# A change to a kernel

A Trainium2 kernel in raw Bass. Each change is traced through the code before it is run; then its result is given, and at the end why.

## The inputs

From the reference program:

~~~python
D_MODEL = 1024
BATCH = 1
SEQ = 256
DEPTH = 2
CHUNK = 64
N_A_LAYERS = DEPTH // 2
N_B_LAYERS = DEPTH - N_A_LAYERS
HEAD_DIM = 64
MIX_WIDTH = D_MODEL
MEM_HEADS = 4
MEM_WIDTH = MEM_HEADS * HEAD_DIM
MIXER_WIDTH = MIX_WIDTH - MEM_WIDTH
POOL_WINDOWS = (2, 4, 8, 16)
POOL_GROUPS = len(POOL_WINDOWS)
POOL_GROUP_WIDTH = MIXER_WIDTH // POOL_GROUPS
ATTN_HEADS = MIXER_WIDTH // HEAD_DIM
KV_HEADS = 4
GQA_GROUP = ATTN_HEADS // KV_HEADS
WINDOW = 128
WINDOW_CHUNKS = WINDOW // CHUNK
ROT_DIM = HEAD_DIM // 4
ROPE_THETA = 500000.0
D_FF = ((8 * D_MODEL // 3 + 127) // 128) * 128
N_MEM = 256
EPS = 1e-6
NEG_INF = -1e30
kernel_name = 'hybrid_pool_swa_sink_yoco_encoder'
_drawn_inputs = setup_inputs
def setup_inputs(seed: int = 0) -> dict:
    key = jax.random.key(seed)
    ks = jax.random.split(key, 26)
    def nrm(k, shape, fan_in):
        return jax.random.normal(k, shape, jnp.float32) * (fan_in ** -0.5)
    def gain(k, shape):
        return 1.0 + 0.05 * jax.random.normal(k, shape, jnp.float32)
    start = jax.random.randint(ks[2], (BATCH, 1), 0, 4096, dtype=jnp.int32) * CHUNK
    positions = (start + jnp.arange(SEQ, dtype=jnp.int32)[None, :]).astype(jnp.int32)
    return {
        'x': jax.random.normal(ks[0], (BATCH, SEQ, D_MODEL), jnp.float32),
        'mem': jax.random.normal(ks[1], (BATCH, N_MEM, D_MODEL), jnp.float32),
        'positions': positions,
        'ffn1_norm': gain(ks[3], (DEPTH, D_MODEL)),
        'ffn1_w_gate_up': nrm(ks[4], (DEPTH, D_MODEL, 2 * D_FF), D_MODEL),
        'ffn1_w_down': nrm(ks[5], (DEPTH, D_FF, D_MODEL), D_FF),
        'mix_norm': gain(ks[6], (DEPTH, D_MODEL)),
        'w_in': nrm(ks[7], (DEPTH, D_MODEL, MIX_WIDTH), D_MODEL),
        'w_out': nrm(ks[8], (DEPTH, MIX_WIDTH, D_MODEL), MIX_WIDTH),
        'pool_w': nrm(ks[9], (N_A_LAYERS, POOL_GROUPS, POOL_GROUP_WIDTH, POOL_GROUP_WIDTH), POOL_GROUP_WIDTH),
        'pool_scale': gain(ks[10], (N_A_LAYERS, MIXER_WIDTH)),
        'attn_q_norm': gain(ks[11], (N_B_LAYERS, HEAD_DIM)),
        'attn_sinks': 0.5 * jax.random.normal(ks[12], (N_B_LAYERS, ATTN_HEADS), jnp.float32),
        'kv_norm': gain(ks[13], (D_MODEL,)),
        'w_kv': nrm(ks[14], (D_MODEL, 2 * KV_HEADS * HEAD_DIM), D_MODEL),
        'k_norm': gain(ks[15], (HEAD_DIM,)),
        'mem_norm': gain(ks[16], (DEPTH, D_MODEL)),
        'w_mem_kv': nrm(ks[17], (DEPTH, D_MODEL, 2 * MEM_WIDTH), D_MODEL),
        'mem_q_norm': gain(ks[18], (DEPTH, HEAD_DIM)),
        'mem_k_norm': gain(ks[19], (DEPTH, HEAD_DIM)),
        'ffn2_norm': gain(ks[20], (DEPTH, D_MODEL)),
        'ffn2_w_gate_up': nrm(ks[21], (DEPTH, D_MODEL, 2 * D_FF), D_MODEL),
        'ffn2_w_down': nrm(ks[22], (DEPTH, D_FF, D_MODEL), D_FF),
    }
def setup_inputs(seed=0):
    import zlib
    import numpy as np
    out = dict(_drawn_inputs(seed))
    spreads = {}
    factors = {'attn_q_norm': 8.0,
     'attn_sinks': 8.0,
     'kv_norm': 7.912,
     'k_norm': 8.0,
     'mem_norm': 8.0,
     'mem_q_norm': 8.0,
     'mem_k_norm': 8.0}
    for name, (base, spread) in spreads.items():
        noise = np.random.default_rng([zlib.crc32(name.encode()), seed]).standard_normal(out[name].shape)
        drawn = base * np.exp(spread * noise) if base else spread * noise
        out[name] = __import__('jax').numpy.asarray(drawn.astype(out[name].dtype))
    for name, factor in factors.items():
        out[name] = (out[name] * factor).astype(out[name].dtype)
    return out
~~~

## The kernel

This version passes the check below. Parts that the changes do not touch are left out, as marked.

~~~python
from contextlib import ExitStack
import numpy as np
import concourse.bass as bass
from concourse import mybir
F32 = mybir.dt.float32
F32R = mybir.dt.float32r
I32 = mybir.dt.int32
ALU = mybir.AluOpType
ACT = mybir.ActivationFunctionType
AX = mybir.AxisListType
P = 128
D = 1024
S = 256
NT = S // P
KC = D // P
FF = ((8 * D // 3 + 127) // 128) * 128
FB = 256
STEPS = FF // FB
HD = 64
MIXER = 768
# ... lines 21 to 26 left out
GC = GW // 2
# ... lines 28 to 37 left out
SUM_BANK = 0
GU_BANK = 4
TR_BANK = 6
FIRST_BANKS = ((SUM_BANK, SUM_BANK + 1), (SUM_BANK + 2, SUM_BANK + 3))
RS_BANK = SUM_BANK + 1
# ... lines 43 to 83 left out
GAINS = 9
FIRST_GAINS = 2
WEIGHT_GAIN = {"mkv0": 2, "mkv1": 3}
SPLIT_GAIN = {"H0": 0, "H45": 1, "H2": 4, "H7": 5, "H3": 6, "H8": 7, "K45": 8}
SUMS = ["H0", "M", "H2", "H3", "H45", "H7", "H8"]
TURNS = ["H0", "M", "H2", "Y0", "H3", "H45", "H7", "Y1", "H8"]
SCALES = ["H0", "H2", "H3", "K45", "H45", "H7", "H8"]
SPLITS = ["H0", "M", "H2", "Y0", "H3", "K45", "H45", "H7", "Y1", "H8"]
SPLIT_INTO = {"M": "side", "Y0": "y", "Y1": "y", "K45": "y"}
STEP_OF = {"H0": 0, "H2": 1, "H3": 2, "H45": 3, "H7": 4, "H8": 5}
# ... lines 94 to 96 left out
HEADTS = [("mq0", 7, 1), ("mk0", 6, 0), ("k1", 6, 2), ("mk1", 1, 3)]
QUERIES = [(0, 0), (0, 1), (1, 0), (1, 1)]
QUERY_BANK = (6, 7, 1, 3)
ROUNDS = [("mem", 0, 0, MEMH, 2 * P), ("mem", 1, 0, MEMH, 2 * P),
          ("band", 0, 0, 8, P), ("band", 1, 0, 8, P), ("band", 0, 8, 4, P), ("mem", 0, 0, MEMH, 2 * P),
          ("band", 1, 8, 4, P), ("mem", 1, 0, MEMH, 2 * P)]
LAYER_ROUNDS = [(0, 2), (2, 8)]
Z_ORDER = [(0, 1), (0, 0), (1, 0), (1, 1)]
POOL_PAIRS = (3, 0, 1, 2)
ROUND_BANK = (6, 4, 4, 6, 4, 6, 4, 6)
TURN_BANK = {("H0", 0, 1): 0, ("H0", 1, 1): 2, ("Y0", 0, 0): 0, ("Y0", 0, 1): 1, ("Y0", 1, 0): 2, ("Y0", 1, 1): 3,
          ("Y1", 0, 0): 0, ("Y1", 0, 1): 3, ("Y1", 1, 0): 2, ("Y1", 1, 1): 7}
SMALL_LOADS = 23
SOFT = 1024
def shape_constants():
    ident = np.eye(P, dtype=np.float32)
    t = np.arange(S)
    band = np.zeros((S, GROUPS, S), np.float32)
    inv_count = np.zeros((S, GROUPS), np.float32)
    for g, w in enumerate(WINDOWS):
        count = np.minimum(t + 1, w)
        inside = (t[:, None] <= t[None, :]) & (t[:, None] > t[None, :] - w)
# ... lines 119 to 123 left out
    return {
        "c_ident": ident,
        "c_band0": np.ascontiguousarray(band[0:P]),
        "c_band1": np.ascontiguousarray(band[P:S, :, P:S]),
# ... lines 128 to 130 left out
def encoder_kernel(nc, a, out):
    with ExitStack() as ctx:
        def sb(name, shape, dt=F32):
            return ctx.enter_context(nc.sbuf_tensor(name, shape, dt))
        def sem(name):
            return ctx.enter_context(nc.semaphore(name))
        ps = ctx.enter_context(nc.psum_tensor("ps", [P, 8, 512], F32))
# ... lines 138 to 144 left out
        both = sb("mainT", [P, KC, 2, S], F32R)
        tr_hi = {n: sb(f"{n}T_hi", [P, KC, S], F32R) for n in ("side", "y")}
        tr_lo = {n: sb(f"{n}T_lo", [P, KC, S], F32R) for n in ("side", "y")}
        tr_hi["main"], tr_lo["main"] = both[:, :, 0, :], both[:, :, 1, :]
        zp_hi, zp_lo = (x["y"][:, :, :].rearrange("p k t -> p (k t)")[:, 0:NT * MIXER].rearrange("p (t d) -> p t d", t=NT)
                        for x in (tr_hi, tr_lo))
        gate_up_f = sb("gate_up_f", [P, 2, 2, S])
# ... lines 152 to 160 left out
        kT = sb("kT", [P, KVH, S])
        mkT = sb("mkT", [P, MEMH // 2, S])
        mqT = sb("mqT", [P, MEMH // 2, S])
# ... lines 164 to 168 left out
        qT = shared[:, 0:8 * S].rearrange("p (n t) -> p n t", n=8)
        probs = sb("probs", [P, 2, SOFT])
        pT = sb("pT", [P, 2, SOFT])
        gain_rows = [pT[0:FIRST_GAINS * KC, 0, 0:P], pT[0:(GAINS - FIRST_GAINS) * KC, 0, P:2 * P]]
        squares = probs[:, 1, :]
        rs_rows = pT[:, 1, 0:S]
        pooledT = [kv_sb[0:GC, :, :].rearrange("p t n -> p (t n)").rearrange("p (c t) -> p c t", c=8),
                   kT[0:GC, :, :].rearrange("p h t -> p (h t)").rearrange("p (c t) -> p c t", c=8)]
        ident = sb("ident", [P, P])
# ... lines 178 to 201 left out
        gain_col = sb("gain_col", [P, GAINS * KC])
# ... lines 203 to 209 left out
        first_landed = [sem(f"first_landed{k}") for k in range(KC)]
# ... lines 211 to 223 left out
        turned = [[sem(f"turned{t}{b}") for b in range(2)] for t in range(NT)]
        scaled = [[sem(f"scaled{t}{b}") for b in range(2)] for t in range(NT)]
        split_hi = [[sem(f"split_hi{t}{b}") for b in range(2)] for t in range(NT)]
        split_lo = [[sem(f"split_lo{t}{b}") for b in range(2)] for t in range(NT)]
# ... lines 228 to 230 left out
        parts_copied = sem("parts_copied")
        gate_summed = sem("gate_summed")
        up_summed = sem("up_summed")
        gate_ready = sem("gate_ready")
        rs_turned = sem("rs_turned")
        rs_ready = sem("rs_ready")
        actT_hi_ready = sem("actT_hi_ready")
# ... lines 238 to 243 stand in the diff
        mkv_ready = sem("mkv_ready")
        kv_done = sem("kv_done")
        kv_ready = sem("kv_ready")
        mixed_ready = sem("mixed_ready")
        warm_ready = sem("warm_ready")
        ones_ready = sem("ones_ready")
        z_done = sem("z_done")
# ... lines 251 to 288 left out
        def sum_of(eng, r, t, b):
            name = SUM_STAGES[r]
            if name.startswith("ffn"):
                if (t, b) == (1, 1):
                    all_used(eng, UNIT[name, "end"])
                else:
                    eng.wait_ge(sum_done, SUM_BASE[r] + 2 * t + b + 1)
            elif t == 0:
                eng.wait_ge(sum_done, SUM_BASE[r] + b + 1)
            else:
                all_used(eng, column_units(name, b)[1])
        def half(w, b):
            return w[:, 2 * b:2 * b + 2, :]
        def split_no(name):
            return SPLITS.index(name) + 1
        def turn_no(name):
            return TURNS.index("H45" if name == "K45" else name) + 1
        def scale_no(name, t, b):
            return SCALES.index(name) + 1 - (b == 0)
        def first_half(part):
            return slice(2 * part, 2 * part + 2)
# ... lines 310 to 312 left out
        def first_gain(k):
            g = SPLIT_GAIN["H0"] * KC + k
            return gain_col[:, g:g + 1]
        def scaled_view(t, b):
            return z[:, t, b * 512:(b + 1) * 512].rearrange("p (k t) -> p k t", k=4)
# ... lines 318 to 331 left out
        def turn_bank(name, t, b):
            return TURN_BANK.get((name, t, b), SUM_BANK + 2 * t + b)
        def turned_view(name, t, b):
            return ps[:, turn_bank(name, t, b), :].rearrange("p (k t) -> p k t", k=4)
# ... lines 336 to 367 left out
        def _(sp):
# ... lines 369 to 445 left out
            for t, b in ((0, 0), (0, 1), (1, 0)):
                sp.wait_ge(h_ready[t][b], 6)
                sp.dma_start(out_dram[:, t, b * 512:(b + 1) * 512],
                             h[:, t, b * 512:(b + 1) * 512]).then_inc(out_landed, 16)
            for e in range(2):
                sp.wait_ge(h_ready[1][1], 6 + e)
                cols = slice(512 + e * 256, 512 + (e + 1) * 256)
                sp.dma_start(out_dram[:, 1, cols], h[:, 1, cols]).then_inc(out_landed, 16)
            sp.wait_ge(out_landed, 16 * (2 * NT + 1))
        @block.gpsimd
        def _(pool):
            step = [0]
            def link(ins):
                step[0] += 1
                ins.then_inc(pool_step, 1)
# ... lines 461 to 468 left out
            def head_roots(entry):
                name, t = (entry, None) if isinstance(entry, str) else entry
                x = HEADNORMS.index(name)
                cols = slice(0, 8) if t is None else slice(8 * t, 8 * t + 8)
# ... lines 473 to 511 left out
            for name, first, n in GAIN_ROWS[1:]:
                src = a[name].rearrange("l (k p) -> (l k) p", p=P) if n == 2 else a[name].rearrange("(k p) -> k p", p=P)
                row = (first - FIRST_GAINS) * KC
                pool.dma_start(gain_rows[1][row:row + n * KC, :], src).then_inc(gains_landed[1], 16)
# ... lines 516 to 537 left out
            row_roots("H8")
        @block.scalar
        def _(act):
            def high(stage, unit, j, halves=(0, 1), turn=0):
                s, c = unit
                landings = 32 if s == UNIT["ffn0", 1][0] else 0
                for b in halves:
# ... lines 545 to 547 left out
                    if stage not in WEIGHT_GAIN:
                        ins = nc.scalar.copy(half(w_hi[s], b), half(w_raw[s], b))
                    else:
                        for kk in (2 * b, 2 * b + 1):
                            g = WEIGHT_GAIN[stage] * KC + 4 * j + kk
                            ins = nc.scalar.activation(w_hi[s][:, kk, :], w_raw[s][:, kk, :], ACT.Copy,
                                                       scale=gain_col[:, g:g + 1])
                    ins.then_inc(hi_ready[s], 1)
            def high_first(k):
                s, _ = FIRST_UNIT[k // 4]
                act.wait_ge(first_landed[k], 16)
                nc.scalar.copy(w_hi[s][:, k % 4, :], w_raw[s][:, k % 4, :]).then_inc(hi_ready[s] if k % 2 else first_hi, 1)
            def high_unit(name, m, halves=(0, 1)):
                high(name, UNIT[name, m], unit_part(name, m)[1], halves)
            def row_sum(name, t):
# ... lines 563 to 570 left out
                else:
                    act.wait_ge(h_ready[t][0], STEP_OF[name])
                    act.wait_ge(h_ready[t][1], STEP_OF[name])
                if c > 0:
                    act.wait_ge(row_summed, c)
                nc.scalar.activation(squares, src[:, t, :], ACT.Square,
                                     accum_out=row_ss[:, c:c + 1]).then_inc(row_summed, 1)
            def split(name, t, b):
                if name in SCALES:
                    act.wait_ge(scaled[t][b], scale_no(name, t, b))
                    src = scaled_view(t, b)
                else:
                    act.wait_ge(turned[t][b], turn_no(name))
# ... lines 584 to 589 stand in the diff
                elif isinstance(c, int) and (f, c) == (0, 0):
                    all_used(act, FIRST_UNIT[1])
                else:
                    s, used = UNIT[f"ffn{f}", "gate"][1]
                    act.wait_ge(weights_used[s], (used + c) * 2 + 2)
                if not isinstance(c, int) or c > 0:
                    act.wait_ge(actT_lo_ready, f * STEPS + c)
                nc.scalar.copy(gate_up_f[:, :, fb, :],
                               ps[:, GU_BANK + 2 * fb:GU_BANK + 2 * fb + 2, S:2 * S]).then_inc(parts_copied, 1)
# ... lines 599 to 601 left out
            def scale_rows(f):
                act.wait_ge(rs_turned, f + 1)
                nc.scalar.copy(rs_rows, ps[:, RS_BANK, 0:S]).then_inc(rs_ready, 1)
            def actT_high(f, c):
# ... lines 606 to 609 left out
                nc.scalar.copy(actT_hi[:, :, :, :].rearrange("p c t n -> p (c t n)"),
                               act_f[:, :, :].rearrange("p c n -> p (c n)")).then_inc(actT_hi_ready, 1)
            def split_first(part):
                act.wait_ge(first_scaled, part + 1)
                nc.scalar.copy(tr_hi["main"][:, first_half(part), 0:P], scaled_view(0, 0)[:, first_half(part), :]).then_inc(
                    first_x_hi[0] if part == 0 else split_hi[0][0], 1)
            def split_gained(part):
                if part == 0:
                    act.wait_ge(first_turned[1], 1)
                else:
                    act.wait_ge(turned[1][0], turn_no("H0"))
                for kk in range(2):
                    k = 2 * part + kk
                    ins = nc.scalar.activation(tr_hi["main"][:, k, P:S], first_turned_view(1, part)[:, kk, :], ACT.Copy,
                                               scale=first_gain(k))
                ins.then_inc(first_x_hi[1] if part == 0 else split_hi[1][0], 1)
            def ffn(f, norm, after, behind=None):
# ... lines 627 to 629 left out
                def first_step():
                    if f == 0:
# ... lines 632 to 635 left out
                        nc.scalar.copy(gain_col[:, FIRST_GAINS * KC:GAINS * KC],
                                       ps[:, RS_BANK, S:S + (GAINS - FIRST_GAINS) * KC]).then_inc(gains_ready, 1)
# ... lines 638 to 695 left out
            def head_copy(y):
# ... lines 697 to 705 left out
                nc.scalar.activation(dst[:, :, :].rearrange("p n t -> p (n t)"), src, ACT.Copy,
                                     scale=head_gain_col[:, g:g + 1]).then_inc(headT_ready, 1)
            def query_copy(n, t):
# ... lines 709 to 712 left out
                if n == 0:
                    ins = nc.scalar.activation(dst, src, ACT.Copy, scale=head_gain_col[:, 4:5])
                else:
                    nc.scalar.activation(dst[:, 0:2, :], src[:, 0:2, :], ACT.Copy, scale=head_gain_col[:, 4:5])
                    ins = nc.scalar.activation(dst[:, 2:4, :], src[:, 2:4, :], ACT.Copy, scale=head_gain_col[:, 5:6])
                ins.then_inc(qT_ready, 1)
            def z_copy(l, n, t):
# ... lines 720 to 724 left out
                scale, src, cols = row_scale(norm, t), ps[:, z_bank(l, t, n), :], slice(n * 512, (n + 1) * 512)
                if l == 0 and n == 0:
                    ins = nc.scalar.activation(zp_hi[:, t, cols], src, ACT.Copy, scale=scale)
                elif l == 0:
                    nc.scalar.activation(z[:, t, MIXER:D], src[:, MIXER - 512:512], ACT.Copy, scale=scale)
                    ins = nc.scalar.activation(zp_hi[:, t, 512:MIXER], src[:, 0:MIXER - 512], ACT.Copy, scale=scale)
                else:
                    ins = nc.scalar.activation(z[:, t, cols], src, ACT.Copy, scale=scale)
                ins.then_inc(z_ready, 1)
# ... lines 734 to 742 left out
            def exponentials(r):
# ... lines 744 to 750 left out
                for n, w, q, head in slots(r):
                    ins = nc.scalar.activation(probs_view(r)[:, n, :], score_view(r)[:, w, q, :], ACT.Exp,
                                               bias=neg_max[:, r % 2, n:n + 1], scale=scale_view(r)[:, head:head + 1],
                                               accum_out=den[:, r % 2, n:n + 1])
                    if q == nh // 2 - 1:
                        ins.then_inc(probs_ready, 1)
            act.dma_start(ident[:, :], a["c_ident"]).then_inc(ident_landed, 16)
# ... lines 758 to 761 left out
            nc.scalar.copy(gain_col[:, 0:FIRST_GAINS * KC], ps[:, TR_BANK, 0:FIRST_GAINS * KC]).then_inc(gains_ready, 1)
# ... lines 763 to 773 left out
            for k in range(4, KC):
# ... lines 775 to 784 left out
                split(after, 0, 0)
                high_unit(name, 1)
                split(after, 1, 0)
                row_sum(after, 0)
                split(after, 0, 1)
                row_sum(after, 1)
                split(after, 1, 1)
            def attention_split_out(name, after):
# ... lines 793 to 799 stand in the diff
                row_sum(after, 1)
                split(after, 1, 1)
            ffn(0, "H0", "H2")
            high_unit("z0b", 0)
            high_unit("z0b", 1)
            high_unit("z0a", 0)
            z_copy(0, 1, 0)
            high_unit("z0a", 1)
# ... lines 808 to 816 left out
            for i, c in enumerate(POOL_PAIRS):
                act.wait_ge(pooled_done, i + 1)
                pair = ps[0:GC, SUM_BANK + i, :].rearrange("p (c t n) -> p c t n", c=2, t=NT)
                for t in range(NT):
                    nc.scalar.copy(pooledT[t][:, 2 * c:2 * c + 2, :], pair[:, :, t, :]).then_inc(pooled_ready, 1)
# ... lines 822 to 836 left out
            for t in range(NT):
                product_done(act, t, kv_done, 1, UNIT["kv", 1])
                act.wait_ge(row_scaled, row_scaled_no("H45", t))
                nc.scalar.activation(kv_sb[:, t, :], ps[:, KV_BANK + t, :], ACT.Copy,
                                     scale=row_scale("H45", t)).then_inc(kv_ready, 1)
# ... lines 842 to 861 left out
            split("Y1", 0, 0)
            high_unit("out1", 1)
            query_copy(1, 0)
            split("Y1", 1, 0)
# ... lines 866 to 872 left out
            split("Y1", 0, 1)
# ... lines 874 to 877 left out
            attention_split_out("ffn3", "H8")
            ffn(3, "H8", None)
        @block.vector
        def _(dve):
            step_count = [0]
            def link(ins):
                step_count[0] += 1
                ins.then_inc(dve_step, 1)
                dve.wait_ge(dve_step, step_count[0])
            def low(stage, unit, j, halves=(0, 1), turn=0):
                s, c = unit
                for b in halves:
                    dve.wait_ge(hi_ready[s], (c + turn) * 2 + (b + 1))
                    if stage not in WEIGHT_GAIN:
                        ins = nc.vector.tensor_tensor(half(w_lo[s], b), half(w_raw[s], b), half(w_hi[s], b).bitcast(F32),
                                                      ALU.subtract)
                    else:
                        for kk in (2 * b, 2 * b + 1):
                            g = WEIGHT_GAIN[stage] * KC + 4 * j + kk
                            ins = nc.vector.scalar_tensor_tensor(
                                out=w_lo[s][:, kk, :], in0=w_raw[s][:, kk, :], scalar=gain_col[:, g:g + 1],
                                in1=w_hi[s][:, kk, :].bitcast(F32), op0=ALU.mult, op1=ALU.subtract)
                    ins.then_inc(lo_ready[s], 1)
            def low_first(k):
# ... lines 902 to 906 left out
                nc.vector.tensor_tensor(w_lo[s][:, k % 4, :], w_raw[s][:, k % 4, :], w_hi[s][:, k % 4, :].bitcast(F32),
                                        ALU.subtract).then_inc(lo_ready[s] if k % 2 else first_lo, 1)
            def low_unit(name, m, halves=(0, 1)):
                low(name, UNIT[name, m], unit_part(name, m)[1], halves)
            def scale(name, t, b):
                g = SPLIT_GAIN[name] * KC + 4 * b
                dve.wait_ge(turned[t][b], turn_no(name))
                if name == "H45":
                    dve.wait_ge(split_lo[t][b], split_no("K45"))
                    dve.wait_ge(split_hi[t][b], split_no("K45"))
                nc.vector.tensor_tensor(scaled_view(t, b), turned_view(name, t, b),
                                        gain_col[:, g:g + 4].unsqueeze(2).to_broadcast([P, 4, P]),
                                        ALU.mult).then_inc(scaled[t][b], 1)
            def split(name, t, b):
                dest = SPLIT_INTO.get(name, "main")
                hi = tr_hi[dest][:, 4 * b:4 * b + 4, t * P:(t + 1) * P]
                lo = tr_lo[dest][:, 4 * b:4 * b + 4, t * P:(t + 1) * P]
# ... lines 924 to 929 stand in the diff
                else:
                    dve.wait_ge(turned[0][0], turn_no("H0"))
                g = SPLIT_GAIN["H0"] * KC + 2 * part
                nc.vector.tensor_tensor(scaled_view(0, 0)[:, first_half(part), :], first_turned_view(0, part),
                                        gain_col[:, g:g + 2].unsqueeze(2).to_broadcast([P, 2, P]),
                                        ALU.mult).then_inc(first_scaled, 1)
            def split_first(part):
                if part == 0:
                    dve.wait_ge(first_x_hi[0], 1)
                else:
                    dve.wait_ge(split_hi[0][0], split_no("H0"))
                nc.vector.tensor_tensor(tr_lo["main"][:, first_half(part), 0:P], scaled_view(0, 0)[:, first_half(part), :],
                                        tr_hi["main"][:, first_half(part), 0:P].bitcast(F32), ALU.subtract).then_inc(
                    first_x_lo[0] if part == 0 else split_lo[0][0], 1)
            def split_gained(part):
                if part == 0:
                    dve.wait_ge(first_x_hi[1], 1)
                else:
                    dve.wait_ge(split_hi[1][0], split_no("H0"))
                for kk in range(2):
                    k = 2 * part + kk
                    ins = nc.vector.scalar_tensor_tensor(
                        out=tr_lo["main"][:, k, P:S], in0=first_turned_view(1, part)[:, kk, :], scalar=first_gain(k),
                        in1=tr_hi["main"][:, k, P:S].bitcast(F32), op0=ALU.mult, op1=ALU.subtract)
                ins.then_inc(first_x_lo[1] if part == 0 else split_lo[1][0], 1)
            def scaled_split(name, t, b):
                scale(name, t, b)
                split(name, t, b)
            def adds(f, c, fb):
# ... lines 959 to 961 left out
                nc.vector.tensor_tensor(silu_g[:, fb, :], ps[:, bank, 0:S], silu_g[:, fb, :],
                                        ALU.add).then_inc(gate_summed, 1)
                nc.vector.tensor_tensor(act_f[:, fb, :], ps[:, bank + 1, 0:S], act_f[:, fb, :],
                                        ALU.add).then_inc(up_summed, 1)
            def gate_scale(f, c, fb):
# ... lines 967 to 969 left out
                nc.vector.tensor_tensor(silu_g[:, fb, :], silu_g[:, fb, :], rs_rows, ALU.mult).then_inc(gate_ready, 1)
# ... lines 971 to 973 left out
            def gated(f, c, fb):
                dve.wait_ge(silu_ready, (f * STEPS + c) * 2 + (fb + 1))
                nc.vector.scalar_tensor_tensor(out=act_f[:, fb, :], in0=act_f[:, fb, :], scalar=0.5,
                                               in1=silu_g[:, fb, :], op0=ALU.mult, op1=ALU.mult).then_inc(act_ready, 1)
            def act_low(dst, e):
                dve.wait_ge(actT_hi_ready, e + 1)
                hi = actT_hi if dst is actT_lo else endT_hi
                nc.vector.tensor_tensor(dst[:, :, :, :].rearrange("p c t n -> p (c t n)"),
                                        act_f[:, :, :].rearrange("p c n -> p (c n)"),
                                        hi[:, :, :, :].rearrange("p c t n -> p (c t n)").bitcast(F32),
                                        ALU.subtract).then_inc(actT_lo_ready, 1)
            def residual(r, norm, t, b):
                sum_of(dve, r, t, b)
                weight = 1.0
                if norm is not None:
                    dve.wait_ge(row_scaled, row_scaled_no(norm, t))
                    weight = row_scale(norm, t)
                part = h[:, t, b * 512:(b + 1) * 512]
                nc.vector.scalar_tensor_tensor(out=part, in0=ps[:, SUM_BANK + 2 * t + b, :], scalar=weight, in1=part,
                                               op0=ALU.mult, op1=ALU.add).then_inc(h_ready[t][b], 1)
            def ffn(f, norm, after, behind=None):
# ... lines 995 to 1047 left out
                if after is None:
                    residual(r, norm, 0, 0)
                    part = h[:, 1, 512:1024]
                    nc.vector.scalar_tensor_tensor(out=part, in0=ps[:, SUM_BANK + 3, :], scalar=row_scale(norm, 1),
                                                   in1=part, op0=ALU.mult, op1=ALU.add).then_inc(last_added, 1)
# ... lines 1053 to 1055 left out
                    for e in range(2):
                        dve.wait_ge(last_done, e + 1)
                        part = h[:, 1, 512 + e * 256:512 + (e + 1) * 256]
                        nc.vector.scalar_tensor_tensor(out=part, in0=ps[:, GU_BANK + e, 0:256],
                                                       scalar=row_scale(norm, 1), in1=part,
                                                       op0=ALU.mult, op1=ALU.add).then_inc(h_ready[1][1], 1)
# ... lines 1062 to 1077 left out
            def kv_copy(dst, done, ready, base, name, norm, bank, t):
                product_done(dve, t, done, base // NT + 1, UNIT[name, 1])
                dve.wait_ge(row_scaled, row_scaled_no(norm, t))
                nc.vector.tensor_scalar(dst[:, t, :], ps[:, bank + t, :], row_scale(norm, t), None,
                                        ALU.mult).then_inc(ready, 1)
            def head_sums(name):
# ... lines 1084 to 1088 left out
                nc.vector.tensor_reduce(head_ss[:, HEADNORMS.index(name), 0:n], sq, AX.X, ALU.add).then_inc(head_summed, 1)
# ... lines 1090 to 1107 left out
            def query_turn(n, t):
# ... lines 1109 to 1112 left out
                turn_pairs(v, 8, slice(t, t + 1), rot["q"]).then_inc(q_ready, 1)
            def query_sums(n, t):
# ... lines 1115 to 1117 left out
                nc.vector.tensor_reduce(head_ss[:, x, 8 * t:8 * t + 8], head_scratch.rearrange("p (n d) -> p n d", d=HD),
                                        AX.X, ALU.add).then_inc(head_summed, 1)
            def gained_tables():
                dve.wait_ge(rope_ready, 1)
                for first, i in ((0, 0), (8, 1)):
                    for place, (table, half_no) in enumerate(((6, 0), (7, 1), (6, 1), (7, 0))):
                        g = rot_gain[:, i, half_no * RH:(half_no + 1) * RH].unsqueeze(1).to_broadcast([P, NT, RH])
                        ins = nc.vector.tensor_tensor(rope[:, first + place, :, :], rope[:, table, :, :], g, ALU.mult)
                link(ins)
            def rope_tables():
# ... lines 1128 to 1132 left out
                link(nc.vector.tensor_tensor(ang, posf.unsqueeze(2).to_broadcast([P, NT, RH]),
                                             inv_freq[:, :].unsqueeze(1).to_broadcast([P, NT, RH]), ALU.mult))
                link(nc.vector.tensor_scalar(whole, ang, 1.0 / (4096 * 2 * np.pi), MAGIC, ALU.mult, ALU.add))
                link(nc.vector.tensor_scalar(whole, whole, -MAGIC, 4096.0, ALU.add, ALU.mult))
                def less(turns, q):
                    link(nc.vector.scalar_tensor_tensor(out=ang, in0=turns, scalar=-q, in1=ang, op0=ALU.mult, op1=ALU.add))
                less(whole, q1)
                less(whole, q2)
                link(nc.vector.tensor_scalar(part, ang, 1.0 / (2 * np.pi), MAGIC, ALU.mult, ALU.add))
                link(nc.vector.tensor_scalar(part, part, -MAGIC, None, ALU.add))
# ... lines 1143 to 1147 left out
                link(nc.vector.tensor_scalar(part, to_sin, -1.0, None, ALU.mult))
                link(nc.vector.tensor_tensor(to_cos, part, to_sin, ALU.min))
                nc.vector.tensor_scalar(to_cos, to_cos, float(np.pi / 2), None, ALU.add).then_inc(angle_ready, 1)
            def maxima(r):
# ... lines 1152 to 1161 left out
                if kind == "band":
                    s = by_half(sinks[:, h0:h0 + nh])
                    link(nc.vector.tensor_tensor(slot_order(mx), slot_order(mx), scale_of, ALU.mult))
                    link(nc.vector.tensor_tensor(slot_order(mx), slot_order(mx), s, ALU.max))
                    nc.vector.tensor_tensor(slot_order(sink_p[:, r % 2, 0:nh]), s, slot_order(mx), ALU.subtract)
                    nc.vector.tensor_scalar(neg, mx, -1.0, None, ALU.mult).then_inc(max_ready, 1)
                else:
                    nc.vector.scalar_tensor_tensor(out=slot_order(neg), in0=slot_order(mx), scalar=-1.0, in1=scale_of,
                                                   op0=ALU.mult, op1=ALU.mult).then_inc(max_ready, 1)
            def probs_copy(r):
# ... lines 1172 to 1181 left out
                if kind == "band":
                    link(nc.vector.tensor_tensor(dn, dn, sink_p[:, r % 2, 0:nh], ALU.add))
                link(nc.vector.reciprocal(dn, dn))
            def output(r):
# ... lines 1186 to 1188 left out
                nc.vector.tensor_tensor(
                    ycat[:, t, base:base + nh * HD].rearrange("p (q w d) -> p q w d", w=2, d=HD),
                    ps[:, ROUND_BANK[r], 0:nh * HD].rearrange("p (q w d) -> p q w d", w=2, d=HD),
                    den[:, r % 2, 0:nh].rearrange("p (w q) -> p q w", w=2).unsqueeze(3).to_broadcast([P, nh // 2, 2, HD]),
                    ALU.mult).then_inc(o_ready, 1)
            def pool_split_out(name, after):
                r = SUM_STAGES.index("out0")
                low_unit(name, 0, (0,))
                residual(r, None, 0, 0)
                low_unit(name, 0, (1,))
                scale(after, 0, 0)
                residual(r, None, 1, 0)
                split(after, 0, 0)
                low_unit(name, 1, (0,))
                scale(after, 1, 0)
                residual(r, None, 0, 1)
                split(after, 1, 0)
                scale(after, 0, 1)
                low_unit(name, 1, (1,))
                residual(r, None, 1, 1)
                split(after, 0, 1)
                scaled_split(after, 1, 1)
            def attention_split_out(name, after):
                r = SUM_STAGES.index("out1")
                output(7)
                low_unit(name, 0, (0,))
                residual(r, None, 0, 0)
                split("Y1", 1, 1)
# ... lines 1217 to 1226 stand in the diff
                scaled_split(after, 1, 1)
                low_unit(name, 1, (1,))
            dve.wait_ge(gains_ready, 1)
            scale_first(0)
            split_gained(0)
            split_first(0)
            low_first(0)
            low_first(1)
# ... lines 1235 to 1237 left out
            scale("H0", 0, 1)
            low_first(2)
            scale("H0", 1, 1)
# ... lines 1241 to 1248 left out
            def pool_output(t):
                for g in range(GROUPS):
                    dve.wait_ge(pool_y_done, t + 1)
                    nc.vector.scalar_tensor_tensor(
                        out=ycat[:, t, g * GW:(g + 1) * GW],
                        in0=ps[:, SUM_BANK + 2 * t + g // 2, (g % 2) * GW:(g % 2 + 1) * GW],
                        scalar=inv_count[:, t, g:g + 1], in1=pool_scale[:, g * GW:(g + 1) * GW],
                        op0=ALU.mult, op1=ALU.mult).then_inc(pool_y_ready, 1)
            def pool_low(n, t):
                cols = slice(0, 512) if n == 0 else slice(512, MIXER)
                dve.wait_ge(row_scaled, row_scaled_no("H2", t))
                dve.wait_ge(z_ready, Z_ORDER.index((0, n)) * NT + t + 1)
                nc.vector.scalar_tensor_tensor(out=zp_lo[:, t, cols], in0=ps[:, z_bank(0, t, n), 0:cols.stop - cols.start],
                                               scalar=row_scale("H2", t), in1=zp_hi[:, t, cols].bitcast(F32),
                                               op0=ALU.mult, op1=ALU.subtract).then_inc(pool_lo_ready, 1)
# ... lines 1264 to 1297 left out
            scale("H45", 0, 0)
            scale("H45", 1, 0)
# ... lines 1300 to 1303 left out
            scale("H45", 0, 1)
            scale("H45", 1, 1)
# ... lines 1306 to 1309 left out
            def keys():
# ... lines 1311 to 1316 left out
                link(turn_pairs(head_view("k1"), 0, slice(0, NT), rot["k1"]))
                for t in range(NT):
                    ins = nc.vector.tensor_copy(twice_keys[:, t, :, :, :],
                                                head_view("k1")[:, t, :, :].unsqueeze(2).to_broadcast([P, KVH, 2, HD]))
                ins.then_inc(head_ready, 1)
# ... lines 1322 to 1329 left out
            mkv1 = (mkv_sb, mkv_done, mkv_ready, NT, "mkv1", "M", SUM_BANK)
# ... lines 1331 to 1345 left out
            split("Y1", 0, 0)
# ... lines 1347 to 1352 left out
            split("Y1", 1, 0)
# ... lines 1354 to 1360 left out
            split("Y1", 0, 1)
# ... lines 1362 to 1367 left out
            attention_split_out("ffn3", "H8")
            ffn(3, "H8", None)
        @block.tensor
        def _(pe):
            def turn(name, src, t, b):
                for k in range(4):
                    c = (4 * b + k) * P
                    mm = pe.transpose(ps[:, turn_bank(name, t, b), k * P:(k + 1) * P], src[:, t, c:c + P], ident[:, :])
                mm.then_inc(turned[t][b], 1)
            def turn_first(t, part):
                pe.wait_ge(first_x_landed[t] if part == 0 else x_landed[t][0], 16)
                for kk in range(2):
                    k = 2 * part + kk
                    mm = pe.transpose(first_turned_view(t, part)[:, kk, :], h[:, t, k * P:(k + 1) * P], ident[:, :])
                mm.then_inc(first_turned[t] if part == 0 else turned[t][0], 1)
            def turn_h(name, t, b):
                if name == "H0":
                    pe.wait_ge(x_landed[t][b], 16)
# ... lines 1386 to 1391 stand in the diff
                elif (t, b) == (0, 1):
                    pe.wait_ge(rs_ready, 1)
                    pe.wait_ge(gains_ready, 2)
                turn("M", ycat, t, b)
            def turn_scales(f, norm):
                pe.wait_ge(row_scaled, row_scaled_no(norm, NT - 1))
                for t in range(NT):
                    mm = pe.transpose(ps[:, RS_BANK, t * P:(t + 1) * P], row_scale(norm, t).to_broadcast([P, P]), ident[:, :])
# ... lines 1400 to 1402 left out
            def long_product(units, k, fb, j, tokens=slice(0, S), start=False, stop=False):
                cols = slice(j * FB + fb * P, j * FB + (fb + 1) * P)
                return pe.matmul(gate_sums(fb, j)[:, :, tokens], w_hi[units[k // 4][0]][:, k % 4, cols],
                                 both[:, k, :, tokens], start=start, stop=stop)
            def short_product(units, k, fb, j, tokens=slice(0, S)):
                cols = slice(j * FB + fb * P, j * FB + (fb + 1) * P)
                return pe.matmul(gate_sums(fb, j)[:, 0, tokens], w_lo[units[k // 4][0]][:, k % 4, cols],
                                 both[:, k, 0, tokens], start=False, stop=False)
            def gate_products(units, k, fb, tile, start, stop):
                tokens = slice(0, S) if tile is None else slice(tile * P, (tile + 1) * P)
# ... lines 1413 to 1423 left out
            def first_high(k, blocks):
                s, _ = FIRST_UNIT[k // 4]
                if blocks[0] == 0:
                    for t in range(NT):
                        if k == 0:
                            pe.wait_ge(first_x_lo[t], 1)
                        elif k in (2, 4):
                            pe.wait_ge(split_lo[t][k // 4], split_no("H0"))
# ... lines 1432 to 1435 left out
                for fb in blocks:
                    for j in range(2):
                        cols = slice(j * FB + fb * P, j * FB + (fb + 1) * P)
                        pe.matmul(ps[:, GU_BANK + 2 * fb + j, :], w_hi[s][:, k % 4, cols],
                                  both[:, k, :, :].rearrange("p c t -> p (c t)"), start=k == 0, stop=False)
            def first_low(k, blocks):
# ... lines 1442 to 1447 left out
                for fb in blocks:
                    for j in range(2):
                        cols = slice(j * FB + fb * P, j * FB + (fb + 1) * P)
                        mm = pe.matmul(ps[:, GU_BANK + 2 * fb + j, 0:S], w_lo[s][:, k % 4, cols], both[:, k, 0, :],
                                       start=False, stop=k == KC - 1)
                if blocks[-1] == 1 and k % 2 == 1:
                    mm.then_inc(weights_used[s], 1)
                if blocks == (0,) and k == KC - 1:
# ... lines 1456 to 1459 left out
            def first_step():
# ... lines 1461 to 1471 left out
                for fb in range(2):
                    for k in range(5, KC):
                        first_piece(k, (fb,))
                pe.wait_ge(gains_landed[1], 16 * (len(GAIN_ROWS) - 1))
                pe.transpose(ps[:, RS_BANK, S:S + (GAINS - FIRST_GAINS) * KC], gain_rows[1],
                             ident[0:(GAINS - FIRST_GAINS) * KC, 0:(GAINS - FIRST_GAINS) * KC]).then_inc(gains_turned, 1)
# ... lines 1478 to 1482 left out
            def product(units, turn, t, dst, src, split_name, wait_src, hook=None, chunks=range(KC)):
                for k in chunks:
# ... lines 1485 to 1488 left out
                    if wait_src and kk == 0:
                        pe.wait_ge(split_lo[t][k // 4], split_no(split_name))
# ... lines 1491 to 1507 left out
            def ffn(f, norm, after, first_hook=None):
# ... lines 1509 to 1549 left out
                def first_gate_up(hook):
# ... lines 1551 to 1554 left out
                    for t in range(NT):
                        pe.wait_ge(split_lo[t][0], split_no(norm))
# ... lines 1557 to 1567 left out
                    for t in range(NT):
                        pe.wait_ge(split_lo[t][1], split_no(norm))
# ... lines 1570 to 1607 left out
                def last_halves():
                    s, _ = UNIT[name, "end"]
                    for e in range(2):
                        cols = slice(e * 256, (e + 1) * 256)
# ... lines 1612 to 1626 left out
                if f == 0:
                    for t in range(NT):
                        for b in range(2):
                            pe.wait_ge(split_lo[t][b], split_no("M"))
# ... lines 1631 to 1677 left out
            def scores(r):
# ... lines 1679 to 1683 left out
                for q in range(nh // 2):
# ... lines 1685 to 1693 left out
                    for w in range(2):
                        rows = slice(w * HD, (w + 1) * HD)
# ... lines 1696 to 1705 left out
                    for to, qs, ks in pair:
                        pe.matmul(to[CHUNK:P, :], qs[:, P + CHUNK:S], ks[:, P:S], start=True, stop=True)
# ... lines 1708 to 1711 left out
            def turn_probs(r):
                kind, t, h0, nh, width = ROUNDS[r]
                blocks = nh * width // P // 2
                for b in range(2):
                    pe.wait_ge(probs_ready, 2 * r + b + 1)
                    for j in range(blocks):
                        c = (b * blocks + j) * P
                        mm = pe.transpose(ps[:, ROUND_BANK[r] + b, j * P:(j + 1) * P], probs[:, r % 2, c:c + P], ident[:, :])
                    mm.then_inc(probs_turned, 1)
            def values(r):
                kind, t, h0, nh, width = ROUNDS[r]
                for n, w, q, head in slots(r):
# ... lines 1724 to 1727 left out
                    if kind == "mem":
                        v = mkv_sb[:, :, 256 + head * HD:256 + (head + 1) * HD]
                        for b in range(2):
                            j = (2 * n + b) * P
                            for i in range(2):
                                tokens = slice(i * CHUNK, (i + 1) * CHUNK)
# ... lines 1734 to 1749 left out
            def pooled():
                pe.wait_ge(band_ready, 3)
                for i, g in enumerate(POOL_PAIRS):
                    pe.wait_ge(pool_lo_ready, NT if i == 0 else 2 * NT)
                    for c in (2 * g, 2 * g + 1):
                        dst = ps[0:GC, SUM_BANK + i, (c % 2) * S:(c % 2 + 1) * S]
                        cols = slice(c * GC, (c + 1) * GC)
                        pe.matmul(dst, zp_hi[:, 0, cols], band0_r[g // 2][:, g % 2, :], start=True, stop=False)
                        pe.matmul(dst, zp_lo[:, 0, cols], band0_r[g // 2][:, g % 2, :], start=False, stop=False)
                        pe.matmul(dst[:, P:S], zp_hi[:, 1, cols], band1_r[:, g, :], start=False, stop=False)
                        mm = pe.matmul(dst[:, P:S], zp_lo[:, 1, cols], band1_r[:, g, :], start=False, stop=True)
                    mm.then_inc(pooled_done, 1)
            def pool_products(t):
                pe.wait_ge(pooled_ready, 4 * NT)
                for g in range(GROUPS):
                    dst = ps[:, SUM_BANK + 2 * t + g // 2, (g % 2) * GW:(g % 2 + 1) * GW]
# ... lines 1766 to 1769 left out
            def out_part(l, t, n, j, hook=None):
                mm = product(column_units(f"out{l}", n), 0, t, ps[:, SUM_BANK + 2 * t + n, :], "y", f"Y{l}", True, hook,
                             range(4 * j, 4 * j + 4))
                if t == 0 and j == 1:
                    mm.then_inc(sum_done, 1)
            def turning(after, **at):
                def hook(k):
                    for where, (t, b) in at.items():
                        if k == int(where[1:]):
                            turn_h(after, t, b)
                return hook
            def pool_out_ends(after):
                out_part(0, 0, 0, 1)
                out_part(0, 1, 0, 1, turning(after, k6=(0, 0)))
                out_part(0, 0, 1, 1, turning(after, k6=(1, 0)))
                out_part(0, 1, 1, 1, turning(after, k6=(0, 1)))
            def attention_out_ends(after, first, second):
# ... lines 1787 to 1793 stand in the diff
                        turn_h(name, 1, 1)
                return hook
            pe.wait_ge(warm_ready, 1)
            def keep_warm(n):
                for _ in range(n):
                    pe.matmul(ps[:, GU_BANK, :], warm[:, 0:P], warm[:, :], start=True, stop=True)
            keep_warm(WARM_PRODUCTS[0])
            pe.wait_ge(ident_landed, 16)
            pe.wait_ge(gains_landed[0], 16)
            pe.transpose(ps[:, TR_BANK, 0:FIRST_GAINS * KC], gain_rows[0],
                         ident[0:FIRST_GAINS * KC, 0:FIRST_GAINS * KC]).then_inc(gains_turned, 1)
# ... lines 1805 to 1810 left out
            z0b = ("z0b", "main", "H2")
# ... lines 1812 to 1824 left out
            z0a = ("z0a", "main", "H2")
# ... lines 1826 to 1844 left out
            out_part(0, 0, 0, 0, last_turn)
            pe.wait_ge(split_lo[0][1], split_no("Y0"))
            out_part(0, 0, 1, 0)
            out_part(0, 1, 0, 0)
            pe.wait_ge(split_lo[1][1], split_no("Y0"))
            out_part(0, 1, 1, 0)
# ... lines 1851 to 1934 left out
            pe.wait_ge(split_lo[0][1], split_no("Y1"))
            out_part(1, 1, 1, 0, part_11)
            attention_out_ends("H8", end_00, end_01)
            ffn(3, "H8", None, end_tile("H8"))
# ... lines 1939 to 1956 left out
~~~

## The check

Each version is built for the chip and then run in the instruction-level simulator with its race detector on. The run must end, and the outputs must be finite and agree with the reference within bounds. A version can fail by a data race, a semaphore race, a deadlock, NaN or inf, wrong values, a read of memory that it has not written, or a refusal by the build. The simulator fills memory that was never written with NaN and refuses most reads of bytes that still belong to an earlier tile.

## Change 1, to the kernel above

~~~diff
--- before.py
+++ after.py
@@ -238,6 +238,9 @@
         actT_lo_ready = sem("actT_lo_ready")
         sum_done = sem("sum_done")
         last_done = sem("last_done")
+        half_added = sem("half_added")
+        half_scaled = sem("half_scaled")
+        half_hi = sem("half_hi")
         last_added = sem("last_added")
         h_ready = [[sem(f"h_ready{t}{b}") for b in range(2)] for t in range(NT)]
         mkv_done = sem("mkv_done")
@@ -584,6 +587,14 @@
                     src = turned_view(name, t, b)
                 nc.scalar.copy(tr_hi[SPLIT_INTO.get(name, "main")][:, 4 * b:4 * b + 4, t * P:(t + 1) * P],
                                src).then_inc(split_hi[t][b], 1)
+            def split_halves(name):
+                for n in range(2):
+                    if n == 0:
+                        act.wait_ge(half_scaled, 1)
+                    else:
+                        act.wait_ge(scaled[1][0], scale_no(name, 1, 0))
+                    nc.scalar.copy(tr_hi["main"][:, first_half(n), P:S], scaled_view(1, 0)[:, first_half(n), :]).then_inc(
+                        half_hi if n == 0 else split_hi[1][0], 1)
             def parts(f, c, fb):
                 if fb == 0:
                     act.wait_ge(gu_done, f * STEPS + c + 1)
@@ -793,7 +804,7 @@
                 high_unit(name, 0)
                 split("Y1", 1, 1)
                 split(after, 0, 0)
-                split(after, 1, 0)
+                split_halves(after)
                 split(after, 0, 1)
                 high_unit(name, 1)
                 row_sum(after, 0)
@@ -924,6 +935,30 @@
                 dve.wait_ge(split_hi[t][b], split_no(name))
                 nc.vector.tensor_tensor(lo, scaled_view(t, b) if name in SCALES else turned_view(name, t, b),
                                         hi.bitcast(F32), ALU.subtract).then_inc(split_lo[t][b], 1)
+            def residual_halves(r):
+                sum_of(dve, r, 1, 0)
+                for n in range(2):
+                    cols = slice(n * 256, (n + 1) * 256)
+                    nc.vector.scalar_tensor_tensor(out=h[:, 1, cols], in0=ps[:, SUM_BANK + 2, cols], scalar=1.0,
+                                                   in1=h[:, 1, cols], op0=ALU.mult, op1=ALU.add).then_inc(
+                        half_added if n == 0 else h_ready[1][0], 1)
+            def scale_halves(name):
+                dve.wait_ge(turned[1][0], turn_no(name))
+                for n in range(2):
+                    g = SPLIT_GAIN[name] * KC + 2 * n
+                    nc.vector.tensor_tensor(scaled_view(1, 0)[:, first_half(n), :],
+                                            turned_view(name, 1, 0)[:, first_half(n), :],
+                                            gain_col[:, g:g + 2].unsqueeze(2).to_broadcast([P, 2, P]),
+                                            ALU.mult).then_inc(half_scaled if n == 0 else scaled[1][0], 1)
+            def split_halves(name):
+                for n in range(2):
+                    if n == 0:
+                        dve.wait_ge(half_hi, 1)
+                    else:
+                        dve.wait_ge(split_hi[1][0], split_no(name))
+                    ins = nc.vector.tensor_tensor(tr_lo["main"][:, first_half(n), P:S], scaled_view(1, 0)[:, first_half(n), :],
+                                                  tr_hi["main"][:, first_half(n), P:S].bitcast(F32), ALU.subtract)
+                ins.then_inc(split_lo[1][0], 1)
             def scale_first(part):
                 if part == 0:
                     dve.wait_ge(first_turned[0], 1)
@@ -1217,10 +1252,10 @@
                 low_unit(name, 0, (1,))
                 residual(r, None, 0, 1)
                 scaled_split(after, 0, 0)
-                residual(r, None, 1, 0)
-                scale(after, 1, 0)
+                residual_halves(r)
+                scale_halves(after)
+                split_halves(after)
                 scale(after, 0, 1)
-                split(after, 1, 0)
                 split(after, 0, 1)
                 residual(r, None, 1, 1)
                 low_unit(name, 1, (0,))
@@ -1386,6 +1421,16 @@
                 else:
                     pe.wait_ge(h_ready[t][b], STEP_OF[name])
                 turn(name, h, t, b)
+            def turn_h_halves(name):
+                for n in range(2):
+                    if n == 0:
+                        pe.wait_ge(half_added, 1)
+                    else:
+                        pe.wait_ge(h_ready[1][0], STEP_OF[name])
+                    for k in (2 * n, 2 * n + 1):
+                        mm = pe.transpose(ps[:, turn_bank(name, 1, 0), k * P:(k + 1) * P], h[:, 1, k * P:(k + 1) * P],
+                                          ident[:, :])
+                mm.then_inc(turned[1][0], 1)
             def turn_mem(t, b):
                 if (t, b) == (0, 0):
                     pe.wait_ge(mem_landed, 16)
@@ -1787,7 +1832,10 @@
                 out_part(1, 0, 0, 1, first)
                 out_part(1, 0, 1, 1, second)
                 out_part(1, 1, 0, 1, turning(after, k5=(0, 0), k7=(0, 1)))
-                out_part(1, 1, 1, 1, turning(after, k5=(1, 0)))
+                def turn_late_half(k):
+                    if k == 5:
+                        turn_h_halves(after)
+                out_part(1, 1, 1, 1, turn_late_half)
             def end_tile(name):
                 def hook(k):
                     if k == 3:
~~~

### Trace

1. The diff, hunk by hunk.
 - Semaphores: adds `half_added`, `half_scaled`, `half_hi`.
 - Scalar: adds `split_halves`, which copies `scaled_view(1, 0)` into `tr_hi["main"]`, chunks 0:2 then 2:4, tokens P:S.
 - Scalar `attention_split_out`: `split(after, 1, 0)` becomes `split_halves(after)`.
 - Vector: adds `residual_halves` (reads bank `SUM_BANK + 2`, updates `h[:, 1, 0:512]`), `scale_halves` (turned bank into `z`) and `split_halves` (into `tr_lo["main"]`).
 - Vector `attention_split_out`: uses the three, and the low split of (1, 0) moves ahead of `scale(after, 0, 1)`.
 - Tensor: adds `turn_h_halves`, four transposes into `turn_bank(name, 1, 0)`.
 - Tensor `attention_out_ends`: the k == 5 hook of the last `out_part` calls it instead of `turn_h(after, 1, 0)`.

2. New semaphore counts. `attention_split_out("ffn3", "H8")` runs once on each engine and `attention_out_ends("H8", ...)` once, so each new semaphore rises once to 1, and its single wait asks for 1. `h_ready[1][0]`, `scaled[1][0]`, `split_hi[1][0]`, `turned[1][0]` and `split_lo[1][0]` still get one increment each for H8, from the second half (`turned` and `split_lo` from the last instruction). No count shifts: `STEP_OF["H8"]` is 5, `turn_no("H8")` is 9, `scale_no("H8", 1, 0)` is 6 (index 6, plus 1, minus 1). The total number of semaphores cannot be formed, since lines are left out.

3. Does any wait form a cycle? Vector's `sum_of(dve, r, 1, 0)` goes to the `all_used(...)` of `column_units("out1", 0)`, i.e. column-0 products. The tensor queue issues `out_part(1, 1, 0, 1)` before the last `out_part`, where the hook sits. Vector then adds half 0 and half 1 without waiting for the tensor engine, so `half_added` and `h_ready[1][0]` both arrive. The tensor engine turns both halves, and Vector's `scale_halves` proceeds. Scalar is at `split_halves` after `split("Y1", 1, 1)`, which a turn on the tensor engine feeds earlier, and `split(after, 0, 0)`, which Vector feeds earlier. Vector's low half 0 waits on `half_hi`, which needs only `half_scaled`. No edge runs back, so the chain moves.

4. Data through `z` and the main halves. `scale_halves` n = 0 writes k 0:2 with gains `SPLIT_GAIN["H8"] * 8` = 56, columns 56:58; n = 1 writes k 2:4 with 58:60. The old `scale` used 56:60, so the values agree. Scalar reads k 0:2 after `half_scaled`, and k 2:4 after `scaled[1][0]`. Vector subtracts half 0 after `half_hi` and half 1 after `split_hi[1][0]` reaches `split_no("H8")` = 10. Each source is written and signalled before its read. These operands have the same dtypes as before.

5. Does the single increment on the second low half cover the first? Both are Vector instructions, whose queue is strict FIFO, and the increment is attached to a Vector instruction rather than a nop. The first half is issued ahead on the same in-order datapath. No reader of the low half sits between them on Vector itself.

6. `turn_h_halves` source reads. Transposes k = 0, 1 read `h[:, 1, 0:256]`, exactly the columns updated by half 0 before `half_added`. Transposes k = 2, 3 read 256:512 after `h_ready[1][0] >= 5`. The reads of `h` are ordered after their writes.

7. The destination bank of the transposes. `TURN_BANK` has no H8 entry; its keys are H0, Y0 and Y1. So `turn_bank("H8", 1, 0)` is `SUM_BANK + 2 * 1 + 0` = bank 2. Transposes k = 0, 1 write bank 2 columns 0:256, and k = 2, 3 write columns 256:512.

8. Who still uses bank 2 at that moment? `residual_halves` reads `ps[:, SUM_BANK + 2, cols]`, also bank 2:
 - Vector n = 0 reads bank 2, columns 0:256, then increments `half_added`.
 - Vector n = 1 reads bank 2, columns 256:512, then increments `h_ready[1][0]`.
 - Tensor n = 0 waits `half_added >= 1` and then writes bank 2, columns 0:256, with k = 0 and 1.
 Question: does anything hold the first two transposes until Vector n = 1 is done? Their only new wait is `half_added`, met by n = 0 alone. The `h_ready[1][0]` wait comes before k = 2, after the first two transposes are issued. Earlier tensor waits, such as the hooks for (0, 0) and (0, 1), concern residuals that Vector issues before `residual_halves`. Nothing on the tensor queue up to k = 0 observes completion of n = 1.

9. Do disjoint columns make this harmless? The Trainium skill's PSUM page says that a TensorE write and a VectorE read on the same bank and 32-partition quadrant collide even at disjoint columns, and that the hardware raises an error rather than arbitrating. Both accesses span all 128 partitions, so all four quadrants are shared. Bytes do not overlap, but the bank does, and the required guard is by bank.

10. Is overlap likely, or only allowed? Vector n = 1 follows n = 0 in the queue with no wait between them. The tensor engine may already be parked on `half_added` at k = 5, since Vector does `residual(0, 1)` and `scaled_split(after, 0, 0)` before `residual_halves`. The release then falls just as n = 1 begins reading 256 columns per partition. In any case nothing orders the pair.

11. Contrast with the old order. `turn_h` waited on `h_ready[1][0] >= 5` before any transpose, and the single residual had read the whole bank by then. That wait no longer protects k = 0, 1. The first-step halves use `FIRST_BANKS` ((0, 1), (2, 3)), giving each token tile a pair of banks, and `last_halves` results are read from `GU_BANK + e`, one bank per half. The new split shares one bank instead.

12. Remaining places. `scale_halves` waits for `turned[1][0]`, after all four transposes, so its reads of bank 2 do not meet tensor writes of the same turn. The last `out_part` accumulates in bank 3, which the transposes leave alone. The values themselves would be right if the accesses did not meet.

13. Weighing: counts, gains, operands and wait cycles close. The first fault met is bank 2, where transposes k = 0, 1, released by `half_added`, are unordered with Vector's second-half read of the same bank. The missing order exists on every schedule. The forecast is a race reported as a PSUM bank conflict, before any wrong value would show.

Verdict before the run: it fails with a data race (chance of passing: 6 in 100).

### Result

The version failed with a data race.

~~~text
PsumBankConflict: PSUM bank conflict (core 0): PE WRITE(ps) and the earlier DVE READ(ps) both use PSUM bank 2, partitions 0-31, and nothing orders them: the earlier instruction is DVE instruction #794 and engine PE is only synchronized with DVE instructions through #793.
Prior Instruction I-3046 : DVE TensorScalarPtr out=[dt.float32@h_set+1280:[[2048, 128], [1, 256]]] in=[dt.float32@ps_set+1280:[[4096, 128], [1, 256]], 1, dt.float32@h_set+1280:[[2048, 128], [1, 256]]] op0=AluOpType.mult reverse0=False op1=AluOpType.add reverse1=False apply_transpose=False is_tensor_scalar_addr=False is_scalar_tensor_tensor=True is_tensor_tensor_scan=False negate_second_output=False  update:S[h_ready10]++1
Current Instruction I-5708 :  PE Matmult wait:S[half_added]>=1 out=[dt.float32@ps_set+1024:[[4096, 128], [1, 128]]] in=[dt.float32@ident_set:[[128, 128], [1, 128]], dt.float32@h_set+1024:[[2048, 128], [1, 128]]] start_tensor_calc=True stop_tensor_calc=True is_transpose=True tile_size=(128, 128) tile_position=(0, 0) 
~~~

## Trying a fix

Step 8 found this fault. DVE instruction #794 is the second half of `residual_halves`, reading bank 2 and raising `h_ready10`. The PE transpose waits only for `half_added`, raised by #793, yet writes bank 2 because `turn_bank("H8", 1, 0)` is 2.

~~~diff
--- before.py
+++ after.py
@@ -106,5 +106,5 @@
 ROUND_BANK = (6, 4, 4, 6, 4, 6, 4, 6)
 TURN_BANK = {("H0", 0, 1): 0, ("H0", 1, 1): 2, ("Y0", 0, 0): 0, ("Y0", 0, 1): 1, ("Y0", 1, 0): 2, ("Y0", 1, 1): 3,
-          ("Y1", 0, 0): 0, ("Y1", 0, 1): 3, ("Y1", 1, 0): 2, ("Y1", 1, 1): 7}
+          ("Y1", 0, 0): 0, ("Y1", 0, 1): 3, ("Y1", 1, 0): 2, ("Y1", 1, 1): 7, ("H8", 1, 0): 0}
 SMALL_LOADS = 23
 SOFT = 1024
~~~

The early transposes now write bank 0. Its last reader, the Vector `scale` of (0, 0), precedes `residual_halves` in Vector order, so `half_added` covers it. `scale_halves` follows through `turned_view`, and no count changes. Bank 0 is likely next written by the ffn3 down sums, after the waits for `split_lo[1][0]`. A left-out earlier use of bank 0 is the main risk. Chance of passing: 88 in 100.

The patched version passed the check.

The run confirms that with the four H8 transposes of (1, 0) in bank 0 no conflict is reported and the values agree; the patched version was not run on a chip. The patch cures the fault: the added entry removes the shared bank and adds no wait. It gives up nothing of the change, since the first two transposes still wait only for `half_added`. That bank 0 stays free until the scaling has read it rests partly on left-out lines, which the forecast guessed with "likely".

## Why change 1 failed

The deciding rule, that order between two engines in PSUM is owed per bank and quadrant rather than per byte, comes from the Trainium skill's PSUM page. Before the change, `turn_h` waited for `h_ready[t][b]` ahead of any transpose, and the whole-bank residual had finished by then.

A chip would be harmed if the two overlap: the skill describes a `PSUM_COLLISION`, status 1004 and mostly wrong data for a colliding read. Not run on a chip.

The trace in hindsight. The forecast was right. Steps 7 and 8 decided it, and step 9 supplied the rule that disjoint columns do not help. The message settles the question of step 8. Recounted: `turn_no` 9, `scale_no` 6, `split_no` 10, gain columns 56:58 and 58:60, all as the trace has them. Step 3 leans partly on left-out lines, such as the bodies of `all_used` and `column_units`; the patched version keeps the same semaphore chain and passed, so no deadlock follows from it.

To carry over. When a whole-bank PSUM read is split in halves, each with its own semaphore, and another engine writes back into that bank after the first half, check that the writer waits for the last read that shares a bank and a 32-partition quadrant with its write, or that it writes another bank, or other quadrants, that is free by then; disjoint columns are not enough.
